# A change to a kernel

A Trainium2 kernel in Tile. Each change is traced through the code before it is run; then its result is given, and at the end why.

## The inputs

From the reference program:

~~~python
D_MODEL = 1024
BATCH = 1
SEQ = 1024
DEPTH = 1
N_MEM = 256
MIX_WIDTH = D_MODEL
DA_WIDTH = MIX_WIDTH // 2
CV_WIDTH = MIX_WIDTH - DA_WIDTH
DA_HEADS = 4
DA_VDIM = DA_WIDTH // DA_HEADS
DA_QKDIM = DA_VDIM // 2
ROT_DIM = DA_QKDIM // 4
ROPE_THETA = 500000.0
Q_BLOCK = 128
CV_KERNEL = 31
X_HEADS = 4
X_HEAD_DIM = D_MODEL // X_HEADS
D_FF = 2816
FFN_KERNEL = 3
EPS = 1e-6
Q_COLS = DA_HEADS * 2 * DA_QKDIM
K_COLS = DA_HEADS * 2 * DA_QKDIM
V_COLS = DA_HEADS * DA_VDIM
CV_COLS = 2 * CV_WIDTH
IN_COLS = Q_COLS + K_COLS + V_COLS + CV_COLS
kernel_name = "hybrid_diffattn_conformer_convffn_block"
_drawn_inputs = setup_inputs
def setup_inputs(seed: int = 0) -> dict:
    key = jax.random.key(seed)
    ks = jax.random.split(key, 24)
    f32 = jnp.float32
    def nrm(k, shape, scale):
        return jax.random.normal(k, shape, f32) * scale
    def gain(k, shape):
        return 1.0 + 0.02 * jax.random.normal(k, shape, f32)
    L = DEPTH
    return {
        "x": jax.random.normal(ks[0], (BATCH, SEQ, D_MODEL), f32),
        "mem": jax.random.normal(ks[1], (BATCH, N_MEM, D_MODEL), f32),
        "positions": jnp.broadcast_to(jnp.arange(SEQ, dtype=jnp.int32), (BATCH, SEQ)),
        "norm_mix_g": gain(ks[2], (L, D_MODEL)),
        "w_in": nrm(ks[3], (L, D_MODEL, IN_COLS), D_MODEL ** -0.5),
        "lam_q1": nrm(ks[4], (L, DA_QKDIM), 0.1),
        "lam_k1": nrm(ks[5], (L, DA_QKDIM), 0.1),
        "lam_q2": nrm(ks[6], (L, DA_QKDIM), 0.1),
        "lam_k2": nrm(ks[7], (L, DA_QKDIM), 0.1),
        "subln_g": gain(ks[8], (L, DA_VDIM)),
        "cv_dw_w": nrm(ks[9], (L, CV_KERNEL, CV_WIDTH), CV_KERNEL ** -0.5),
        "cv_dw_b": nrm(ks[10], (L, CV_WIDTH), 0.02),
        "cv_ln_g": gain(ks[11], (L, CV_WIDTH)),
        "cv_ln_b": nrm(ks[12], (L, CV_WIDTH), 0.02),
        "w_out": nrm(ks[13], (L, MIX_WIDTH, D_MODEL), MIX_WIDTH ** -0.5),
        "norm_cross_g": gain(ks[14], (L, D_MODEL)),
        "norm_mem_g": gain(ks[15], (L, D_MODEL)),
        "w_cq": nrm(ks[16], (L, D_MODEL, D_MODEL), D_MODEL ** -0.5),
        "w_ckv": nrm(ks[17], (L, D_MODEL, 2 * D_MODEL), D_MODEL ** -0.5),
        "w_co": nrm(ks[18], (L, D_MODEL, D_MODEL), D_MODEL ** -0.5),
        "norm_ffn_g": gain(ks[19], (L, D_MODEL)),
        "w_up": nrm(ks[20], (L, D_MODEL, 2 * D_FF), D_MODEL ** -0.5),
        "ffn_dw_w": nrm(ks[21], (L, FFN_KERNEL, 2 * D_FF), FFN_KERNEL ** -0.5),
        "w_down": nrm(ks[22], (L, D_FF, D_MODEL), D_FF ** -0.5),
        "norm_final_g": gain(ks[23], (D_MODEL,)),
    }
def setup_inputs(seed=0):
    import zlib
    import numpy as np
    out = dict(_drawn_inputs(seed))
    spreads = {}
    factors = {'lam_k1': 3.477,
     'lam_q2': 3.695,
     'subln_g': 5.307,
     'cv_dw_b': 3.702,
     'cv_ln_g': 6.04,
     'cv_ln_b': 7.25,
     'norm_cross_g': 8.0,
     'norm_mem_g': 8.0,
     'norm_ffn_g': 4.362,
     'norm_final_g': 2.909}
    for name, (base, spread) in spreads.items():
        noise = np.random.default_rng([zlib.crc32(name.encode()), seed]).standard_normal(out[name].shape)
        drawn = base * np.exp(spread * noise) if base else spread * noise
        out[name] = __import__('jax').numpy.asarray(drawn.astype(out[name].dtype))
    for name, factor in factors.items():
        out[name] = (out[name] * factor).astype(out[name].dtype)
    return out
~~~

## The kernel

This version passes the check below.

~~~python
import math
from contextlib import ExitStack
import concourse.bass as bass
import concourse.tile as tile
from concourse import mybir
from concourse.masks import make_identity
from concourse._compat import with_exitstack
F32 = mybir.dt.float32
F32R = mybir.dt.float32r
BF16 = mybir.dt.bfloat16
I32 = mybir.dt.int32
AF = mybir.ActivationFunctionType
ALU = mybir.AluOpType
AX = mybir.AxisListType
PSUM = bass.MemoryType.PSUM
DRAM = bass.MemoryType.DRAM
P = 128
S = 1024
D = 1024
KT = D // P
NB = S // P
HALF = 512
N_MEM = 256
NH = 4
DV = 128
QK = 64
CV_K = 31
XH = 4
XD = 256
FT = 22
EPS = 1e-6
LAM_INIT = 0.8 - 0.6 * math.exp(-0.3 * 0)
NEG = -1.0e30
MAGIC = 1.5 * 2.0 ** 23
_COLS = {}
_n = 0
for _name, _w in (("g_mix", 8), ("g_cross", 8), ("g_mem", 8), ("g_ffn", 8), ("g_fin", 8), ("cv_b", 4),
                  ("ln_g", 4), ("ln_b", 4), ("subln", 1), ("taps", 4 * CV_K), ("ftaps", 44 * 3)):
    _COLS[_name] = (_n, _w)
    _n += _w
NVEC = _n
def _turn_parts(c):
    f = c - math.floor(c)
    a = math.floor(f * 4096.0) / 4096.0
    b = math.floor((f - a) * 2.0 ** 24) / 2.0 ** 24
    return a, b, f - a - b
@with_exitstack
def hybrid_block_kernel(ctx: ExitStack, tc: tile.TileContext, xT, memT, pos, vecs, lams, ropec,
                        wi, wo, wq, wkv, wc, wu, wd, outT):
    nc = tc.nc
    cp = ctx.enter_context(tc.tile_pool(name="cp", bufs=1))
    pq = ctx.enter_context(tc.tile_pool(name="pq", bufs=8))
    pt = ctx.enter_context(tc.tile_pool(name="pt", bufs=26))
    pw = ctx.enter_context(tc.tile_pool(name="pw", bufs=2))
    sm_ = ctx.enter_context(tc.tile_pool(name="sm", bufs=2))
    big = ctx.enter_context(tc.tile_pool(name="big", bufs=2, space=PSUM))
    bank_scope = ExitStack()
    bank = [bank_scope.enter_context(tc.tile_pool(name="bank", bufs=4, space=PSUM))]
    dr = ctx.enter_context(tc.tile_pool(name="dr", bufs=1, space=DRAM))
    cnt = [0]
    def nm(s):
        cnt[0] += 1
        return f"{s}_{cnt[0]}"
    def R():
        return pt.tile([P, S], F32R, tag="t", name=nm("r"))
    def Q(dt=F32):
        return pq.tile([P, S], dt, tag="q", name=nm("q"))
    def T(dt=F32):
        return pt.tile([P, S], dt, tag="t", name=nm("t"))
    def BIG():
        return big.tile([P, S], F32, tag="big", name=nm("big"))
    def BK():
        return bank[0].tile([P, HALF], F32, tag="bk", name=nm("bk"))
    def small(w, tag="s", bufs=4):
        return sm_.tile([P, w], F32, tag=f"{tag}{w}", name=nm("s"), bufs=bufs)
    def halfT(dt=F32):
        return sm_.tile([P, HALF], dt, tag="half", name=nm("half"), bufs=5)
    def ACC():
        return sm_.tile([P, S], F32, tag="acc", name=nm("acc"), bufs=1)
    def f(ap):
        return ap.bitcast(F32)
    ident = cp.tile([P, P], F32, name="ident")
    make_identity(nc, ident)
    identb = cp.tile([P, P], BF16, name="identb")
    nc.vector.tensor_copy(out=identb, in_=ident)
    maskb = cp.tile([P, P], BF16, name="maskb")
    nc.gpsimd.memset(maskb, 0.0)
    nc.gpsimd.affine_select(out=maskb, in_=maskb, pattern=[[-1, P]], compare_op=ALU.is_ge,
                            fill=NEG, base=0, channel_multiplier=1)
    ones = cp.tile([P, 1], F32, name="ones")
    nc.vector.memset(ones, 1.0)
    mhalf = cp.tile([P, 8], F32, name="mhalf")
    nc.vector.memset(mhalf, -0.5)
    vec = cp.tile([P, NVEC], F32, name="vec")
    warm = cp.tile([P, HALF], BF16, name="warm")
    nc.vector.memset(warm, 1.0)
    act0 = cp.tile([P, 1], F32, name="act0")
    nc.scalar.activation(act0, ones, AF.Square)
    wps = BK()
    for _ in range(9):
        nc.tensor.matmul(wps, warm[:, :P], warm, start=True, stop=True)
    def vcol(name, i=0):
        o, w = _COLS[name]
        return vec[:, o + i:o + i + 1]
    def w4(w, i):
        return w[i].rearrange("p k m -> p (k m)")
    seq = []
    in_order = [16, 12, 0, 1, 17, 13, 2, 3, 18, 14, 4, 5, 6, 7, 19, 15, 8, 9, 10, 11]
    for m in in_order:
        seq.append(("in", m, w4(wi, m), "r"))
    for m in range(16):
        seq.append(("kv", m, w4(wkv, m), "r"))
    for m in range(8):
        seq.append(("out", m, w4(wo, m), "r"))
    for m in range(8):
        seq.append(("cq", m, w4(wq, m), "r"))
    for m in range(8):
        seq.append(("co", m, w4(wc, m), "r"))
    ffn_order = []
    done = 0
    for p_ in range(FT):
        ffn_order.append(("up", p_))
        if p_ >= 2 and p_ % 2 == 0 and p_ < FT - 3:
            ffn_order.append(("dn", done))
            done += 2
    FIN = list(range(done, FT))
    for kind, p_ in ffn_order:
        if kind == "up":
            seq.append(("up", p_, w4(wu, p_), "r"))
            seq.append(("up", FT + p_, w4(wu, FT + p_), "r"))
        else:
            seq.append(("dn", p_, wd[p_], "rd"))
            seq.append(("dn", p_ + 1, wd[p_ + 1], "rd"))
    for p_ in FIN:
        seq.append(("dn", p_, wd[p_], "rd"))
    index = {(a, b): i for i, (a, b, _, _) in enumerate(seq)}
    prepped = {}
    wpos = [0]
    loaded = []
    def load_w():
        kind, m, src, mode = seq[wpos[0]]
        wpos[0] += 1
        raw = pw.tile([P, S], F32, tag="raw", name=nm("raw"), bufs=3)
        nc.sync.dma_start(out=raw, in_=src)
        loaded.append((kind, m, mode, raw))
    def split_w():
        kind, m, mode, raw = loaded.pop(0)
        if mode == "rd":
            hi, lo = R(), R()
        else:
            hi = pw.tile([P, S], F32R, tag="whi", name=nm("whi"), bufs=2)
            lo = pw.tile([P, S], F32R, tag="wlo", name=nm("wlo"), bufs=2)
        nc.scalar.copy(out=hi, in_=raw)
        nc.vector.tensor_tensor(out=lo, in0=raw, in1=f(hi), op=ALU.subtract)
        prepped[(kind, m)] = (hi, lo)
    def need(kind, m, ahead=None):
        if ahead is None:
            ahead = 1
        i = index[(kind, m)]
        while wpos[0] <= min(i + ahead, len(seq) - 1):
            load_w()
            split_w()
        return prepped.pop((kind, m))
    def mm3(out, w, x, start, stop):
        (wh, wl), (xh, xl) = w, x
        nc.tensor.matmul(out, wh, xl, start=start, stop=False)
        nc.tensor.matmul(out, wl, xh, start=False, stop=False)
        nc.tensor.matmul(out, wh, xh, start=False, stop=stop)
    def hs(h):
        return slice(h * HALF, (h + 1) * HALF)
    def bs(b):
        return slice(b * P, (b + 1) * P)
    def proj(w, xs, ks=None, kmajor=True):
        ks = list(range(KT)) if ks is None else list(ks)
        ps = BIG()
        loops = [(k, h) for k in ks for h in range(2)] if kmajor else [(k, h) for h in range(2) for k in ks]
        for k, h in loops:
            mm3(ps[:, hs(h)], (w[0][:, bs(k)], w[1][:, bs(k)]), xs(k, h), k == ks[0], k == ks[-1])
        return ps
    def split(src, hi, lo, scale=None):
        if scale is None:
            nc.scalar.copy(out=hi, in_=src)
            nc.vector.tensor_tensor(out=lo, in0=src, in1=f(hi), op=ALU.subtract)
        else:
            nc.scalar.mul(hi, src, scale)
            nc.vector.scalar_tensor_tensor(out=lo, in0=src, scalar=scale, in1=f(hi), op0=ALU.mult, op1=ALU.subtract)
    def rstd(src, n, dim):
        t = small(n)
        nc.vector.tensor_scalar(out=t, in0=src, scalar1=1.0 / dim, scalar2=EPS, op0=ALU.mult, op1=ALU.add)
        r = small(n)
        nc.gpsimd.tensor_tensor(out=r, in0=t, in1=mhalf[:, :n], op=ALU.pow)
        return r
    def stats(acc, blocks, dim):
        ps = BK()
        n = len(blocks)
        for i, tb in enumerate(blocks):
            nc.tensor.matmul(ps[:, i:i + 1], acc[:, bs(tb)], ones, start=True, stop=True)
        return rstd(ps[:, :n], n, dim)
    def bcast(out, r, n):
        for tb in range(n):
            nc.tensor.matmul(out[:, bs(tb)], r[:, tb:tb + 1].to_broadcast([P, P]), ident, start=True, stop=True)
    def square_into(acc, src, first, sl=slice(0, S)):
        if first:
            nc.scalar.activation(acc[:, sl], src, AF.Square)
        else:
            w = sl.stop - sl.start
            sq = T() if w == S else halfT()
            nc.scalar.activation(sq[:, :w], src, AF.Square)
            nc.vector.tensor_tensor(out=acc[:, sl], in0=acc[:, sl], in1=sq[:, :w], op=ALU.add)
    nc.sync.dma_start(out=vec, in_=vecs)
    xr = []
    for k in range(KT):
        t = Q()
        if k == 0:
            kind, m, src, mode = seq[0]
            wpos[0] = 1
            raw = pw.tile([P, S], F32, tag="raw", name=nm("raw"), bufs=3)
            loaded.append((kind, m, mode, raw))
            for h in range(2):
                nc.sync.dma_start(out=t[:, hs(h)], in_=xT[bs(k), hs(h)])
                nc.sync.dma_start(out=raw[:, hs(h)], in_=src[:, hs(h)])
        else:
            nc.sync.dma_start(out=t, in_=xT[bs(k), :])
        xr.append(t)
        if k == 1:
            load_w()
    lamt = sm_.tile([P, HALF], F32, tag="half", name="lamt", bufs=5)
    nc.sync.dma_start(out=lamt[:, :256].rearrange("p (a b) -> p a b", a=4), in_=lams.partition_broadcast(P))
    post = cp.tile([P, 64], I32, name="post")
    nc.sync.dma_start(out=post, in_=bass.AP(tensor=pos.tensor, offset=pos.offset, ap=[[0, 8], [64, 16], [1, 64]]))
    rc = cp.tile([P, 1], F32, name="rc")
    nc.sync.dma_start(out=rc, in_=ropec)
    xs = []
    for k in range(KT):
        hi, lo = R(), R()
        if k == 0:
            _, m, _, raw = loaded.pop(0)
            whi = pw.tile([P, S], F32R, tag="whi", name=nm("whi"), bufs=2)
            wlo = pw.tile([P, S], F32R, tag="wlo", name=nm("wlo"), bufs=2)
            for h in range(2):
                split(xr[k][:, hs(h)], hi[:, hs(h)], lo[:, hs(h)], scale=vcol("g_mix", k))
                split(raw[:, hs(h)], whi[:, hs(h)], wlo[:, hs(h)])
            prepped[("in", m)] = (whi, wlo)
        else:
            last_split = nc.scalar.mul(hi, xr[k], vcol("g_mix", k))
            nc.vector.scalar_tensor_tensor(out=lo, in0=xr[k], scalar=vcol("g_mix", k), in1=f(hi),
                                           op0=ALU.mult, op1=ALU.subtract)
        xs.append((hi, lo))
        if k == 1:
            split_w()
        if k == 3:
            after = last_split
    rxb = T()
    def xs_in(k, h):
        return xs[k][0][:, hs(h)], xs[k][1][:, hs(h)]
    bg = []
    def run_bg(n):
        with tc.high_priority(offset=-500):
            while n > 0 and bg:
                g = bg.pop(0)
                if next(g, StopIteration) is not StopIteration:
                    bg.append(g)
                    n -= 1
    cvx = ExitStack()
    cv = cvx.enter_context(tc.tile_pool(name="cv", bufs=1)).tile([P, 4, S], F32, name="cv")
    po = cvx.enter_context(tc.tile_pool(name="po", bufs=3))
    def conv31(ct, src):
        o, _ = _COLS["taps"]
        def tap(j):
            return vec[:, o + ct * CV_K + j:o + ct * CV_K + j + 1]
        a = cv[:, ct]
        nc.vector.tensor_scalar(out=a, in0=src, scalar1=tap(CV_K - 1), scalar2=vcol("cv_b", ct), op0=ALU.mult, op1=ALU.add)
        yield
        for d in range(1, CV_K):
            nc.vector.scalar_tensor_tensor(out=a[:, d:], in0=src[:, :S - d], scalar=tap(CV_K - 1 - d), in1=a[:, d:],
                                           op0=ALU.mult, op1=ALU.add)
            yield
    def rope_tables():
        n = 64
        cnt_ = [0]
        scr = T()
        def t_(dt=F32):
            cnt_[0] += 1
            return scr[:, (cnt_[0] - 1) * n:cnt_[0] * n]
        def rnd(src, scale, dst):
            nc.vector.tensor_scalar(out=dst, in0=src, scalar1=scale, scalar2=MAGIC, op0=ALU.mult, op1=ALU.add)
            nc.vector.tensor_scalar(out=dst, in0=dst, scalar1=-MAGIC, scalar2=None, op0=ALU.add)
        ang = t_()
        nc.vector.tensor_copy(out=ang, in_=post)
        nc.vector.tensor_scalar(out=ang, in0=ang, scalar1=rc, scalar2=None, op0=ALU.mult)
        acc_a, acc_b, r_ = t_(), t_(), t_()
        nc.vector.memset(acc_a, 0.0)
        nc.vector.memset(acc_b, 0.0)
        tail = t_()
        nc.vector.memset(tail, 0.0)
        for e in (20, 10, 0):
            ca, cb, cc = _turn_parts(2.0 ** e / (2.0 * math.pi))
            rnd(ang, 2.0 ** -e, r_)
            nc.vector.scalar_tensor_tensor(out=ang, in0=r_, scalar=-(2.0 ** e), in1=ang, op0=ALU.mult, op1=ALU.add)
            nc.vector.scalar_tensor_tensor(out=acc_a, in0=r_, scalar=ca, in1=acc_a, op0=ALU.mult, op1=ALU.add)
            nc.vector.scalar_tensor_tensor(out=acc_b, in0=r_, scalar=cb, in1=acc_b, op0=ALU.mult, op1=ALU.add)
            nc.vector.scalar_tensor_tensor(out=tail, in0=r_, scalar=cc, in1=tail, op0=ALU.mult, op1=ALU.add)
            yield
        nc.vector.scalar_tensor_tensor(out=tail, in0=ang, scalar=1.0 / (2.0 * math.pi), in1=tail, op0=ALU.mult, op1=ALU.add)
        rnd(acc_a, 1.0, r_)
        nc.vector.tensor_tensor(out=acc_a, in0=acc_a, in1=r_, op=ALU.subtract)
        nc.vector.tensor_tensor(out=acc_b, in0=acc_b, in1=tail, op=ALU.add)
        nc.vector.tensor_tensor(out=acc_a, in0=acc_a, in1=acc_b, op=ALU.add)
        yield
        res = []
        for shift in (0.0, 0.25):
            u = t_()
            nc.vector.tensor_scalar(out=u, in0=acc_a, scalar1=shift, scalar2=None, op0=ALU.add)
            rnd(u, 1.0, r_)
            nc.vector.tensor_tensor(out=u, in0=u, in1=r_, op=ALU.subtract)
            nc.vector.tensor_scalar(out=u, in0=u, scalar1=2.0 * math.pi, scalar2=3.1415925, op0=ALU.mult, op1=ALU.min)
            nc.vector.tensor_scalar(out=u, in0=u, scalar1=-3.1415925, scalar2=None, op0=ALU.max)
            res.append(u)
            yield
        sn, cs, ns = t_(), t_(), t_()
        nc.scalar.activation(sn, res[0], AF.Sin)
        nc.scalar.activation(cs, res[1], AF.Sin)
        nc.vector.tensor_scalar(out=ns, in0=sn, scalar1=-1.0, scalar2=None, op0=ALU.mult)
        tab = dr.tile([3, 8, S], F32, name="tab")
        flat = tab.rearrange("a f (g t) -> a (f g) t", g=16)
        nc.gpsimd.dma_start(out=flat[0], in_=ns)
        nc.gpsimd.dma_start(out=flat[1], in_=sn)
        nc.gpsimd.dma_start(out=flat[2], in_=cs)
        yield
        nc.gpsimd.dma_start(out=cos_t.rearrange("p t -> p t"), in_=tab[2:3].to_broadcast([16, 8, S]))
        nc.gpsimd.dma_start(out=sin_t.rearrange("p t -> p t"),
                            in_=tab[0:2].rearrange("a f t -> (a f) t").unsqueeze(0).to_broadcast([8, 16, S]))
        yield
    cos_t, sin_t = T(), T()
    bg.append(rope_tables())
    SWAP = [j ^ 8 for j in range(32)]
    def rope(tiles):
        r = T()
        for h in range(NH):
            nc.scalar.dma_start(out=r[h * 32:(h + 1) * 32, :], in_=tiles[h][48:80, :])
        sw = T()
        nc.vector.stream_shuffle(out=sw, in_=r, mask=SWAP)
        nc.vector.tensor_tensor(out=r, in0=r, in1=cos_t, op=ALU.mult)
        nc.vector.tensor_tensor(out=sw, in0=sw, in1=sin_t, op=ALU.mult)
        nc.vector.tensor_tensor(out=r, in0=r, in1=sw, op=ALU.add)
        for h in range(NH):
            nc.scalar.dma_start(out=tiles[h][48:80, :], in_=r[h * 32:(h + 1) * 32, :])
    neglam = cp.tile([P, 1], F32, name="neglam")
    lp = lamt[:, 256:384].rearrange("p (a b) -> p a b", a=2)
    lv = lamt[:, :256].rearrange("p (a b) -> p a b", a=4)
    le = cp.tile([P, 2], F32, name="le")
    nc.vector.tensor_tensor(out=lp, in0=lv[:, 0:4:2, :], in1=lv[:, 1:4:2, :], op=ALU.mult)
    nc.vector.tensor_reduce(out=le, in_=lp, axis=AX.X, op=ALU.add)
    nc.scalar.activation(le, le, AF.Exp)
    nc.vector.tensor_tensor(out=neglam, in0=le[:, 1:2], in1=le[:, 0:1], op=ALU.subtract)
    nc.vector.tensor_scalar(out=neglam, in0=neglam, scalar1=-LAM_INIT, scalar2=None, op0=ALU.add)
    g08 = cp.tile([P, 1], F32, name="g08")
    nc.vector.tensor_scalar(out=g08, in0=vcol("subln"), scalar1=1.0 - LAM_INIT, scalar2=None, op0=ALU.mult)
    rx = None
    qk = [None] * 8
    def gate(c, ps):
        sg = T()
        nc.vector.tensor_tensor(out=sg, in0=ps, in1=rxb, op=ALU.mult)
        nc.scalar.activation(sg, sg, AF.Sigmoid)
        nc.vector.tensor_tensor(out=sg, in0=sg, in1=rxb, op=ALU.mult)
        return sg
    def gated(c, ps, sg):
        nc.vector.tensor_tensor(out=sg, in0=ps, in1=sg, op=ALU.mult)
        bg.append(conv31(c, sg))
    def qk_out(m, parts):
        t = Q()
        for sl, ps in parts:
            nc.vector.scalar_tensor_tensor(out=t[:, sl], in0=ps, scalar=1.0 / math.sqrt(QK) if m < 4 else 1.0,
                                           in1=rxb[:, sl], op0=ALU.mult, op1=ALU.mult)
        qk[m] = t
    NBG = 6
    with tc.manual_schedule(engines={mybir.EngineType.PE}):
        w, w2 = need("in", 16), need("in", 12, 0)
        ps, ps2 = BIG(), BIG()
        for k in range(KT):
            for p_, w_ in ((ps, w), (ps2, w2)):
                for h in range(2):
                    mm3(p_[:, hs(h)], (w_[0][:, bs(k)], w_[1][:, bs(k)]), xs_in(k, h), k == 0, k == KT - 1)
        acc = ACC()
        with tc.issue_after(after.ins):
            for k in range(KT):
                square_into(acc, xr[k], k == 0)
        w = need("in", 0)
        ps3 = [BK(), BK()]
        for k in range(KT):
            for h in range(2):
                mm3(ps3[h], (w[0][:, bs(k)], w[1][:, bs(k)]), xs_in(k, h), k == 0, k == KT - 1)
            if k == 1:
                rx = stats(acc, range(NB), D)
            if k == 3:
                for h in range(2):
                    b = BK()
                    bcast(b, rx[:, 4 * h:4 * h + 4], 4)
                    nc.scalar.copy(out=rxb[:, hs(h)], in_=b)
    gated(0, ps2, gate(0, ps))
    qk_out(0, [(hs(0), ps3[0]), (hs(1), ps3[1])])
    sg = None
    for m in in_order[3:16]:
        w = need("in", m)
        ps = proj(w, xs_in)
        if m >= 16:
            sg = gate(m - 16, ps)
        elif m >= 12:
            gated(m - 12, ps, sg)
        else:
            qk_out(m, [(slice(0, S), ps)])
            if m % 4 == 3:
                rope(qk[m - 3:m + 1])
        run_bg(NBG)
    vsb = [T() for _ in range(4)]
    def vproj(h):
        w = need("in", 8 + h)
        ps = proj(w, xs_in)
        vt = [halfT(), halfT()]
        for half in range(2):
            nc.scalar.copy(out=vt[half], in_=ps[:, hs(half)])
        for half in range(2):
            b = BK()
            for i in range(4):
                nc.tensor.transpose(b[:, bs(i)], vt[half][:, bs(i)], ident)
            for i in range(4):
                tb = half * 4 + i
                nc.scalar.mul(vsb[tb // 2][:, (tb % 2) * HALF + h * P:][:, :P], b[:, bs(i)], rx[:, tb:tb + 1])
    kv_dr = dr.tile([XH, 2, P, S], F32, name="kv_dr")
    kvc = {}
    def kcols(k):
        return slice((k % 4) * N_MEM, (k % 4 + 1) * N_MEM)
    def mem_prep():
        memr = []
        for j in range(2):
            t = pw.tile([P, S], F32, tag="raw", name=nm("memr"), bufs=3)
            nc.sync.dma_start(out=t.rearrange("p (k t) -> p k t", k=4),
                              in_=memT[j * 512:(j + 1) * 512].rearrange("(k p) t -> p k t", p=P))
            memr.append(t)
        sq = ACC()
        nc.scalar.activation(sq, memr[0], AF.Square)
        for half in range(2):
            t = halfT()
            nc.scalar.activation(t, memr[1][:, hs(half)], AF.Square)
            nc.vector.tensor_tensor(out=sq[:, hs(half)], in0=sq[:, hs(half)], in1=t, op=ALU.add)
        for k in range(KT):
            nc.scalar.mul(memr[k // 4][:, kcols(k)], memr[k // 4][:, kcols(k)], vcol("g_mem", k))
        yield
        mss = BK()
        for tb in range(2):
            for j in range(4):
                nc.tensor.matmul(mss[:, tb:tb + 1], sq[:, j * N_MEM + tb * P:][:, :P], ones, start=j == 0, stop=j == 3)
        rmem = rstd(mss[:, :2], 2, D)
        mgh, mgl = [R() for _ in range(2)], [R() for _ in range(2)]
        for j in range(2):
            split(memr[j], mgh[j], mgl[j])
        yield
        mb_ps = BK()
        bcast(mb_ps, rmem, 2)
        rmb = sm_.tile([P, N_MEM], F32, tag="rmb", name="rmb", bufs=1)
        nc.scalar.copy(out=rmb, in_=mb_ps[:, :N_MEM])
        kvc.update(mg=(mgh, mgl), r=rmem, rb=rmb)
        yield
    def mem_kv(u):
        mgh, mgl = kvc["mg"]
        kf = halfT()
        kt = R()
        ps = MB()
        for ct in range(2):
            w = need("kv", 2 * u + ct)
            for k in range(KT):
                mm3(ps[:, ct * N_MEM:(ct + 1) * N_MEM], (w[0][:, bs(k)], w[1][:, bs(k)]),
                    (mgh[k // 4][:, kcols(k)], mgl[k // 4][:, kcols(k)]), k == 0, k == KT - 1)
                if k % 2 == 1:
                    yield 0.65
        if u < 4:
            rmb = kvc["rb"]
            nc.vector.tensor_tensor(out=kf.rearrange("p (c t) -> p c t", c=2), in0=ps.rearrange("p (c t) -> p c t", c=2),
                                    in1=rmb.unsqueeze(1).to_broadcast([P, 2, N_MEM]), op=ALU.mult)
        else:
            nc.scalar.copy(out=kf, in_=ps)
        if u < 4:
            split(kf, kt[:, hs(0)], kt[:, hs(1)])
            nc.gpsimd.dma_start(out=kv_dr[u % 4, u // 4], in_=f(kt))
        else:
            lanes.append(mem_turn(u, kf, kt))
    def mem_turn(u, kf, kt):
        rmem = kvc["r"]
        yield
        yield
        b = TB()
        for j in range(2):
            for ct in range(2):
                nc.tensor.transpose(b[:, bs(2 * j + ct)], kf[:, bs(2 * ct + j)], ident)
        for j in range(2):
            c = slice(j * N_MEM, (j + 1) * N_MEM)
            nc.scalar.mul(kt[:, c], b[:, c], rmem[:, j:j + 1])
        for j in range(2):
            c = slice(j * N_MEM, (j + 1) * N_MEM)
            nc.vector.scalar_tensor_tensor(out=kt[:, HALF + c.start:HALF + c.stop], in0=b[:, c], scalar=rmem[:, j:j + 1],
                                           in1=f(kt[:, c]), op0=ALU.mult, op1=ALU.subtract)
        nc.gpsimd.dma_start(out=kv_dr[u % 4, u // 4], in_=f(kt))
        yield
    yatt = [None] * NH
    s0 = {}
    avs = {}
    busy = [False]
    def scores(u, c):
        h, qb = u["h"], u["qb"]
        nk = (qb + 1) * P
        rows = slice(64 * c, 64 * c + 64)
        ps = u["ps"][c]
        for n0 in range(0, nk, HALF):
            n1 = min(n0 + HALF, nk)
            nc.tensor.matmul(ps[:, n0:n1], qk[h][rows, bs(qb)], qk[4 + h][rows, n0:n1], start=True, stop=n1 < nk)
        nc.tensor.matmul(ps[:, nk - P:nk], identb, maskb, start=False, stop=True)
    def maxima(u, c):
        nk = (u["qb"] + 1) * P
        src = u["ps"][c][:, :nk] if c is not None else u["both"].rearrange("p (s k) -> p s k", s=2)[:, :, :nk]
        out = u["nmx"][:, c:c + 1] if c is not None else u["nmx"]
        nc.vector.tensor_reduce(out=out, in_=src, axis=AX.X, op=ALU.max, negate=True)
    def expo(u, c):
        nk = (u["qb"] + 1) * P
        nc.scalar.activation(u["p"][c], u["ps"][c][:, :nk], AF.Exp, bias=u["nmx"][:, c:c + 1],
                             accum_out=u["sums"][:, c:c + 1])
    def start_unit(h, qb):
        nk = (qb + 1) * P
        if (h, qb // 4) not in s0:
            s0[(h, qb // 4)] = small(4, "s0", 4)
        u = {"h": h, "qb": qb, "sums": small(2, "sums", 6), "nmx": small(2, "nmx", 6)}
        if nk <= HALF:
            both = BIG()
            t = T()
            u.update(both=both, ps=[both[:, hs(0)], both[:, hs(1)]], p=[t[:, :nk], t[:, HALF:HALF + nk]])
        else:
            u.update(both=None, ps=[None, None], p=[None, None])
        return u
    def combine(u):
        h, qb = u["h"], u["qb"]
        rs, cf = small(2, "rs", 6), small(1, "cf", 6)
        nc.vector.reciprocal(out=rs, in_=u["sums"])
        nc.gpsimd.tensor_scalar(out=cf, in0=u["sums"][:, 0:1], scalar1=neglam, scalar2=rs[:, 1:2],
                                op0=ALU.mult, op1=ALU.mult)
        nc.gpsimd.tensor_copy(out=s0[(h, qb // 4)][:, qb % 4:qb % 4 + 1], in_=rs[:, 0:1])
        nc.vector.scalar_tensor_tensor(out=u["p"][0], in0=u["p"][1], scalar=cf, in1=u["p"][0],
                                       op0=ALU.mult, op1=ALU.add)
    def turn(u, part):
        qb = u["qb"]
        if part == 0:
            u["at"] = T()
        j0 = 4 * part
        n = min(4, qb + 1 - j0)
        if n <= 0:
            return
        b = TB()
        for j in range(n):
            nc.tensor.transpose(b[:, bs(j)], u["p"][0][:, bs(j0 + j)], ident)
        nc.scalar.copy(out=u["at"][:, j0 * P:(j0 + n) * P], in_=b[:, :n * P])
    obuf = {}
    def weigh(u):
        h, qb = u["h"], u["qb"]
        key = (h, qb // 4)
        if key not in obuf:
            obuf[key] = [po.tile([P, HALF], F32, tag="o", name=nm("o")), small(4, "ss", 3), 0]
        o, ss, _ = obuf[key]
        av = TB()[:, :P]
        for j in range(qb + 1):
            nc.tensor.matmul(av, u["at"][:, bs(j)], vsb[j // 2][:, (j % 2) * HALF + h * P:][:, :P],
                             start=j == 0, stop=j == qb)
        c = qb % 4
        nc.scalar.copy(out=o[:, bs(c)], in_=av)
        junk = po.tile([P, P], F32, tag="junk", name=nm("junk"), bufs=2)
        nc.scalar.activation(junk, av, AF.Square, accum_out=ss[:, c:c + 1])
        obuf[key][2] += 1
        if obuf[key][2] == 4:
            lanes.append(sub_norm(h, qb // 4))
    def sub_norm(h, half):
        o, ss, _ = obuf.pop((h, half))
        r0 = s0[(h, half)]
        r1 = small(4, "r1", 2)
        nc.gpsimd.tensor_tensor(out=r1, in0=r0, in1=r0, op=ALU.mult)
        nc.gpsimd.tensor_tensor(out=ss, in0=ss, in1=r1, op=ALU.mult)
        nc.gpsimd.tensor_scalar(out=ss, in0=ss, scalar1=1.0 / DV, scalar2=EPS, op0=ALU.mult, op1=ALU.add)
        nc.gpsimd.tensor_tensor(out=ss, in0=ss, in1=mhalf[:, :4], op=ALU.pow)
        nc.gpsimd.tensor_tensor(out=r1, in0=ss, in1=r0, op=ALU.mult)
        nc.vector.tensor_tensor(out=o.rearrange("p (b d) -> p b d", b=4), in0=o.rearrange("p (b d) -> p b d", b=4),
                                in1=r1.unsqueeze(2).to_broadcast([P, 4, P]), op=ALU.mult)
        yield
        if yatt[h] is None:
            yatt[h] = (R(), R())
        for _ in range(4):
            yield
        b = TB()
        for i in range(4):
            nc.tensor.transpose(b[:, bs(i)], o[:, bs(i)], ident)
        split(b, yatt[h][0][:, hs(half)], yatt[h][1][:, hs(half)], scale=g08)
        yield
    yconv = [None] * 4
    normed = [0]
    def conv_in(tb):
        b = TB()
        for ct in range(4):
            nc.tensor.transpose(b[:, bs(ct)], cv[:, ct, bs(tb)], ident)
        dst = halfT()
        nc.scalar.copy(out=dst, in_=b)
        yield
        st = small(6, "bst", 3)
        nc.vector.bn_stats(out=st, in_=dst)
        mv = small(2, "bmv", 3)
        nc.vector.bn_aggr(out=mv, in_=st)
        r, nb = small(1, "cr", 3), small(1, "nb", 3)
        nc.gpsimd.tensor_scalar(out=r, in0=mv[:, 1:2], scalar1=EPS, scalar2=None, op0=ALU.add)
        nc.gpsimd.tensor_tensor(out=r, in0=r, in1=mhalf[:, :1], op=ALU.pow)
        nc.gpsimd.tensor_scalar(out=nb, in0=mv[:, 0:1], scalar1=r, scalar2=-1.0, op0=ALU.mult, op1=ALU.mult)
        nc.scalar.activation(dst, dst, AF.Identity, scale=r, bias=nb)
        for _ in range(3):
            yield
        b = TB()
        for ct in range(4):
            nc.tensor.transpose(b[:, bs(ct)], dst[:, bs(ct)], ident)
        for ct in range(4):
            if ct < 2:
                nc.vector.tensor_scalar(out=cv[:, ct, bs(tb)], in0=b[:, bs(ct)], scalar1=vcol("ln_g", ct),
                                        scalar2=vcol("ln_b", ct), op0=ALU.mult, op1=ALU.add)
            else:
                nc.scalar.activation(cv[:, ct, bs(tb)], b[:, bs(ct)], AF.Identity, scale=vcol("ln_g", ct), bias=vcol("ln_b", ct))
        normed[0] += 1
        yield
    def conv_act():
        for ct in range(4):
            nc.scalar.activation(cv[:, ct], cv[:, ct], AF.Silu)
            hi, lo = R(), R()
            nc.scalar.copy(out=hi, in_=cv[:, ct])
            nc.vector.tensor_tensor(out=lo, in0=cv[:, ct], in1=f(hi), op=ALU.subtract)
            yconv[ct] = (hi, lo)
            yield
    prep = mem_prep()
    for h in range(NH):
        vproj(h)
        if h >= 1:
            next(prep)
        run_bg(NBG)
    bank_scope.close()
    abank_scope = ExitStack()
    abank = abank_scope.enter_context(tc.tile_pool(name="abank", bufs=1, space=PSUM))
    def TB():
        return abank.tile([P, HALF], F32, tag="tb", name=nm("tb"), bufs=3)
    def MB():
        return abank.tile([P, HALF], F32, tag="mb", name=nm("mb"), bufs=1)
    lanes = []
    def advance():
        for g in list(lanes):
            if next(g, StopIteration) is StopIteration:
                lanes.remove(g)
    fillers = []
    credit = [0.0]
    def fill(t):
        credit[0] += t
        while credit[0] > 0 and fillers:
            d = next(fillers[0], None)
            if d is None:
                fillers.pop(0)
                break
            credit[0] -= d
        if not fillers:
            credit[0] = 0.0
    def own(u, o, w):
        t = 0.0
        if u:
            t += (u[1] + 1) * 0.427 + 0.1
        if o:
            t += (o[1] + 1) * 0.107
        if w:
            t += (w[1] + 1) * 0.213
        return t
    QBS = [7, 0, 6, 1, 5, 2, 4, 3]
    plan = [(h, qb) for h in range(NH) for qb in QBS]
    n = len(plan)
    units = []
    run_bg(1000)
    fillers += [mem_kv(i) for i in range(8)]
    conv_next = 0
    acted = False
    CSTEP, CEVERY = 12, 1.5
    T0, T1, TS = 4.5, 4.5, 8
    LT, LW = 2, 3
    with tc.manual_schedule(engines={mybir.EngineType.PE}):
        for step in range(n + LW):
            pick = lambda i: plan[i] if 0 <= i < n else None
            rest = max(0.0, (T0 if step < TS else T1) - own(pick(step), pick(step - LT), pick(step - LW)))
            o = units[step - LT] if 0 <= step - LT < n else None
            wu_ = units[step - LW] if 0 <= step - LW < n else None
            u = None
            if step < n:
                u = start_unit(*plan[step])
                units.append(u)
                if u["both"] is not None:
                    scores(u, 0)
                    scores(u, 1)
                    maxima(u, None)
                else:
                    u["ps"][0] = BIG()
                    scores(u, 0)
                    maxima(u, 0)
            if 0 <= step - 1 < n:
                combine(units[step - 1])
            if wu_:
                weigh(wu_)
            if u:
                if u["both"] is not None:
                    expo(u, 0)
                    expo(u, 1)
                else:
                    u["p"][0] = T()[:, :(u["qb"] + 1) * P]
                    expo(u, 0)
            fill(rest / 3)
            advance()
            if o:
                turn(o, 0)
            fill(rest / 3)
            if u and u["both"] is None:
                u["ps"][1] = BIG()
                scores(u, 1)
                maxima(u, 1)
                u["p"][1] = T()[:, :(u["qb"] + 1) * P]
                expo(u, 1)
            advance()
            fill(rest / 3)
            if o:
                turn(o, 1)
            if step >= CSTEP + conv_next * CEVERY and conv_next < NB:
                lanes.append(conv_in(conv_next))
                conv_next += 1
            if step >= n and normed[0] == NB and not acted:
                acted = True
                lanes.append(conv_act())
        while lanes or fillers or conv_next < NB or not acted:
            if conv_next < NB:
                lanes.append(conv_in(conv_next))
                conv_next += 1
            elif normed[0] == NB and not acted:
                acted = True
                lanes.append(conv_act())
            fill(2.0)
            advance()
    abank_scope.close()
    bank[0] = ctx.enter_context(tc.tile_pool(name="bank2", bufs=4, space=PSUM))
    def xs_out(k, h):
        if k < 4:
            return yatt[k][0][:, hs(h)], yatt[k][1][:, hs(h)]
        return yconv[k - 4][0][:, hs(h)], yconv[k - 4][1][:, hs(h)]
    h_dr = dr.tile([KT, P, S], F32, name="h_dr")
    hn = []
    acc = ACC()
    two = [BIG(), BIG()]
    ws = [need("out", 0, 0), need("out", 1, 0)]
    for ks in ([4, 5, 6, 7], [0, 1, 2, 3]):
        for m in range(2):
            for k in ks:
                for h in range(2):
                    mm3(two[m][:, hs(h)], (ws[m][0][:, bs(k)], ws[m][1][:, bs(k)]), xs_out(k, h), k == 4, k == 3)
    for m in range(8):
        res = Q()
        nc.scalar.dma_start(out=res, in_=xT[bs(m), :])
        if m < 2:
            ps = two[m]
        else:
            ps = proj(need("out", m), xs_out)
        hh = Q()
        nc.vector.tensor_tensor(out=hh, in0=ps, in1=res, op=ALU.add)
        hi, lo = R(), R()
        split(hh, hi, lo, scale=vcol("g_cross", m))
        hn.append((hi, lo))
        nc.scalar.dma_start(out=h_dr[m], in_=hh)
        if m == 0:
            nc.scalar.activation(acc, hh, AF.Square)
        else:
            sq = Q()
            nc.scalar.activation(sq, hh, AF.Square)
            nc.vector.tensor_tensor(out=acc, in0=acc, in1=sq, op=ALU.add)
    cvx.close()
    p2 = ctx.enter_context(tc.tile_pool(name="p2", bufs=5))
    def T2(dt=F32):
        return p2.tile([P, S], dt, tag="t2", name=nm("t2"))
    def xs_cq(k, h):
        return hn[k][0][:, hs(h)], hn[k][1][:, hs(h)]
    ot = {}
    cq = {}
    kvt = {}
    rcs = small(NB, "rcs", 1)
    def cross_q(m):
        w = need("cq", m)
        ps = proj(w, xs_cq)
        hd, ct = m // 2, m % 2
        if ct == 0:
            for half in range(2):
                cq[(hd, half)] = (T2(F32R), T2(F32R)) if half == 0 else (Q(F32R), Q(F32R))
        for half in range(2):
            hi, lo = cq[(hd, half)]
            split(ps[:, hs(half)], hi[:, hs(ct)], lo[:, hs(ct)])
    def kv_load(hd, j):
        if hd < XH:
            kvt[(hd, j)] = Q(F32R)
            nc.sync.dma_start(out=f(kvt[(hd, j)]), in_=kv_dr[hd, j])
    def cross_soft(hd, half):
        ps = BIG()
        hi, lo = cq.pop((hd, half))
        kt = kvt[(hd, 0)]
        for i in range(4):
            o = ps[:, i * N_MEM:(i + 1) * N_MEM]
            for ct in range(2):
                c = slice(ct * HALF + i * P, ct * HALF + (i + 1) * P)
                mm3(o, (hi[:, c], lo[:, c]),
                    (kt[:, ct * N_MEM:(ct + 1) * N_MEM], kt[:, HALF + ct * N_MEM:HALF + (ct + 1) * N_MEM]), ct == 0, ct == 1)
        r = rcs[:, 4 * half:4 * half + 4]
        mx, sums, rs = small(4, "cmx", 3), small(4, "csm", 3), small(4, "crs", 3)
        nc.vector.tensor_reduce(out=mx, in_=ps.rearrange("p (h k) -> p h k", h=4), axis=AX.X, op=ALU.max, negate=True)
        nc.vector.tensor_tensor(out=mx, in0=mx, in1=r, op=ALU.mult)
        p_ = T()
        for i in range(4):
            c = slice(i * N_MEM, (i + 1) * N_MEM)
            nc.scalar.activation(p_[:, c], ps[:, c], AF.Exp, scale=r[:, i:i + 1], bias=mx[:, i:i + 1],
                                 accum_out=sums[:, i:i + 1])
        nc.vector.reciprocal(out=rs, in_=sums)
        pv = p_.rearrange("p (h k) -> p h k", h=4)
        nc.vector.tensor_tensor(out=pv, in0=pv, in1=rs.unsqueeze(2).to_broadcast([P, 4, N_MEM]), op=ALU.mult)
        return p_
    def cross_turn(p_):
        th, tl = R(), R()
        for mb in range(2):
            b = BK()
            for i in range(4):
                nc.tensor.transpose(b[:, bs(i)], p_[:, i * N_MEM + mb * P:][:, :P], ident)
            split(b, th[:, hs(mb)], tl[:, hs(mb)])
        return th, tl
    def cross_pv(hd, half, th, tl):
        oh, ol = R(), R()
        vt = kvt[(hd, 1)]
        for d in range(2):
            b = BK()
            for mb in range(2):
                c = slice(mb * XD + d * P, mb * XD + (d + 1) * P)
                mm3(b, (vt[:, c], vt[:, HALF + c.start:HALF + c.stop]), (th[:, hs(mb)], tl[:, hs(mb)]), mb == 0, mb == 1)
            split(b, oh[:, hs(d)], ol[:, hs(d)])
        ot[(hd, half)] = (oh, ol)
    def xs_co(k, h):
        hi, lo = ot[(k // 2, h)]
        return hi[:, hs(k % 2)], lo[:, hs(k % 2)]
    def co_part(ps, w, ks):
        for k in ks:
            for h in range(2):
                mm3(ps[:, hs(h)], (w[0][:, bs(k)], w[1][:, bs(k)]), xs_co(k, h), k == 0, k == KT - 1)
    cunits = [(hd, half) for hd in range(XH) for half in range(2)]
    soft, turned = {}, {}
    kv_load(0, 0)
    with tc.manual_schedule(engines={mybir.EngineType.PE}):
        wco, co = [], []
        for j in range(10):
            if j < 8:
                cross_q(j)
            if j % 2 == 0 and j > 0:
                kv_load(j // 2 - 1, 1)
                kv_load(j // 2, 0)
            if j == 1:
                rcx = stats(acc, range(NB), D)
                nc.vector.tensor_scalar(out=rcs, in0=rcx, scalar1=1.0 / math.sqrt(XD), scalar2=None, op0=ALU.mult)
            if j >= 2:
                soft[j - 2] = cross_soft(*cunits[j - 2])
            if j == 9:
                wco += [need("co", 0), need("co", 1, 0)]
                co.append(BIG())
                co_part(co[0], wco[0], range(4))
            if j == 8:
                turned[j - 3] = cross_turn(soft.pop(j - 3))
            if j >= 4:
                cross_pv(*cunits[j - 4], *turned.pop(j - 4))
            if j >= 3 and j != 8:
                turned[j - 3] = cross_turn(soft.pop(j - 3))
        co.append(BIG())
        co_part(co[0], wco[0], range(4, 6))
        turned[7] = cross_turn(soft.pop(7))
        cross_pv(*cunits[6], *turned.pop(6))
        co_part(co[1], wco[1], range(6))
        cross_pv(*cunits[7], *turned.pop(7))
        co_part(co[0], wco[0], range(6, 8))
        co_part(co[1], wco[1], range(6, 8))
    h2 = []
    hf = []
    acc = ACC()
    for m in range(8):
        ps = proj(need("co", m), xs_co) if m > 1 else co[m]
        hh = Q()
        hi, lo = R(), R()
        for half in range(2):
            res = halfT()
            nc.scalar.dma_start(out=res, in_=h_dr[m][:, hs(half)])
            nc.vector.tensor_tensor(out=hh[:, hs(half)], in0=ps[:, hs(half)], in1=res, op=ALU.add)
            split(hh[:, hs(half)], hi[:, hs(half)], lo[:, hs(half)], scale=vcol("g_ffn", m))
            square_into(acc, hh[:, hs(half)], m == 0, hs(half))
        h2.append(hh)
        hf.append((hi, lo))
    def xs_up(k, h):
        return hf[k][0][:, hs(h)], hf[k][1][:, hs(h)]
    rfb = ACC()
    def tapped(m, first):
        w = need("up", m, {2 * FT - 1: 2, 2 * FT - 2: 1}.get(m, 3 if m >= FT and (m - FT) % 2 == 0 else 1))
        ps = proj(w, xs_up)
        if first:
            rf = stats(acc, range(NB), D)
            for h in range(2):
                b = BK()
                bcast(b, rf[:, 4 * h:4 * h + 4], 4)
                nc.scalar.copy(out=rfb[:, hs(h)], in_=b)
        up = T2()
        nc.vector.tensor_tensor(out=up, in0=ps, in1=rfb, op=ALU.mult)
        o, _ = _COLS["ftaps"]
        tp = [vec[:, o + m * 3 + j:o + m * 3 + j + 1] for j in range(3)]
        t = T2()
        nc.scalar.mul(t, up, tp[2])
        for d in (1, 2):
            nc.vector.scalar_tensor_tensor(out=t[:, d:], in0=up[:, :S - d], scalar=tp[2 - d], in1=t[:, d:],
                                           op0=ALU.mult, op1=ALU.add)
        return t
    zt = {}
    def up_pair(p_):
        g = tapped(p_, p_ == 0)
        v = tapped(FT + p_, False)
        nc.scalar.activation(g, g, AF.Silu)
        nc.vector.tensor_tensor(out=g, in0=g, in1=v, op=ALU.mult)
        hi, lo = R(), R()
        split(g, hi, lo)
        zt[p_] = (hi, lo)
    def down(c):
        ws = [need("dn", c), need("dn", c + 1)]
        zs = [zt.pop(c), zt.pop(c + 1)]
        for m in range(8):
            ps = BIG()
            for i in range(2):
                for h in range(2):
                    mm3(ps[:, hs(h)], (ws[i][0][:, bs(m)], ws[i][1][:, bs(m)]),
                        (zs[i][0][:, hs(h)], zs[i][1][:, hs(h)]), i == 0, i == 1)
            nc.vector.tensor_tensor(out=h2[m], in0=h2[m], in1=ps, op=ALU.add)
    def final():
        ws, zs = {}, {}
        acc = ACC()
        def evac(m, b, sl):
            nc.vector.tensor_tensor(out=h2[m][:, sl], in0=h2[m][:, sl], in1=b, op=ALU.add)
            square_into(acc, h2[m][:, sl], m == 0, sl)
        def factor(sl):
            return stats(acc, range(sl.start // P, sl.stop // P), D)
        def spread(sl, r):
            rb = BK()
            bcast(rb, r, (sl.stop - sl.start) // P)
            return rb
        def write(sl, rb):
            w = sl.stop - sl.start
            g = S // w
            for m0 in range(0, 8, g):
                o = T()
                for i in range(g):
                    nc.vector.scalar_tensor_tensor(out=o[:, i * w:(i + 1) * w], in0=h2[m0 + i][:, sl], scalar=vcol("g_fin", m0 + i),
                                                   in1=rb[:, :w], op0=ALU.mult, op1=ALU.mult)
                (nc.sync if (m0 // g) % 2 == 0 else nc.scalar).dma_start(
                    out=outT[m0 * P:(m0 + g) * P, sl].rearrange("(i p) t -> p i t", p=P),
                    in_=o.rearrange("p (i t) -> p i t", i=g))
        def part(sl, i, m, b):
            c = FIN[i]
            mm3(b, (ws[c][0][:, bs(m)], ws[c][1][:, bs(m)]), (zs[c][0][:, sl], zs[c][1][:, sl]), i == 0, i == len(FIN) - 1)
        b0, b1 = BIG(), BIG()
        banks = [b0[:, hs(0)], b0[:, hs(1)], b1[:, hs(0)], b1[:, hs(1)], BK(), BK(), BK(), BK()]
        sl = hs(0)
        for i, c in enumerate(FIN):
            ws[c] = need("dn", c, 1)
            zs[c] = zt.pop(c)
            for m in range(8):
                part(sl, i, m, banks[m])
        for m in range(8):
            evac(m, banks[m], sl)
        late = sl
        for sl in (slice(HALF, HALF + 256), slice(HALF + 256, S)):
            for m in range(8):
                b = BK() if m % 2 else BIG()
                b = b[:, :256]
                for i in range(len(FIN)):
                    part(sl, i, m, b)
                evac(m, b, sl)
                if m == 4:
                    r = factor(late)
                if m == 7:
                    rb = spread(late, r)
            write(late, rb)
            late = sl
        write(late, spread(late, factor(late)))
    for kind, p_ in ffn_order:
        if kind == "up":
            up_pair(p_)
        else:
            down(p_)
    final()
def kernel(**inputs):
    import numpy as _np
    import concourse.bacc as _bacc
    import concourse.tile as _tile
    from concourse import mybir as _mybir
    from concourse.bass_utils import run_bass_kernel_spmd as _run
    I = {k: _np.asarray(v) for k, v in inputs.items()}
    def mtiles(w):
        K, M = w.shape
        return w.reshape(K // P, P, M // P, P).transpose(2, 1, 0, 3)
    def cols(v):
        return v.reshape(-1, P).T
    per = []
    for h in range(NH):
        per += [h * P + d for d in list(range(16, 64)) + list(range(16))]
        per += [h * P + 64 + d for d in range(64)]
    w_in = I["w_in"][0]
    w_in = _np.concatenate([w_in[:, :512][:, per], w_in[:, 512:1024][:, per], w_in[:, 1024:]], axis=1)
    vecs = _np.concatenate([
        cols(I["norm_mix_g"][0]), cols(I["norm_cross_g"][0]), cols(I["norm_mem_g"][0]), cols(I["norm_ffn_g"][0]),
        cols(I["norm_final_g"]), cols(I["cv_dw_b"][0]), cols(I["cv_ln_g"][0]), cols(I["cv_ln_b"][0]),
        cols(I["subln_g"][0]),
        I["cv_dw_w"][0].T.reshape(4, P, CV_K).transpose(1, 0, 2).reshape(P, -1),
        I["ffn_dw_w"][0].T.reshape(44, P, 3).transpose(1, 0, 2).reshape(P, -1),
    ], axis=1)
    freq = (500000.0 ** (-_np.arange(0, 16, 2) / 16.0)).astype(_np.float32)
    arr = {
        "xT": I["x"][0].T,
        "memT": I["mem"][0].T,
        "pos": I["positions"][0],
        "vecs": vecs,
        "lams": _np.stack([I["lam_q1"][0], I["lam_k1"][0], I["lam_q2"][0], I["lam_k2"][0]]),
        "ropec": _np.repeat(freq, 16).reshape(P, 1),
        "wi": mtiles(w_in),
        "wo": mtiles(I["w_out"][0]),
        "wq": mtiles(I["w_cq"][0]),
        "wkv": mtiles(I["w_ckv"][0]),
        "wc": mtiles(I["w_co"][0]),
        "wu": mtiles(I["w_up"][0]),
        "wd": I["w_down"][0].reshape(FT, P, D),
    }
    nc = _bacc.Bacc("TRN2", target_bir_lowering=False, num_devices=1)
    arrays, args = {}, {}
    for name, a in arr.items():
        a = _np.ascontiguousarray(a)
        arrays[f"in_{name}_dram"] = a
        args[name] = nc.dram_tensor(f"in_{name}_dram", a.shape, _mybir.dt.from_np(a.dtype), kind="ExternalInput").ap()
    args["outT"] = nc.dram_tensor("out_0_dram", (D, S), F32, kind="ExternalOutput").ap()
    with _tile.TileContext(nc, schedule_with_timeline_sim=True) as tc:
        hybrid_block_kernel(tc, **args)
    r = _run(nc, [arrays], core_ids=[0])
    return _np.ascontiguousarray(r.results[0]["out_0_dram"].T)[None]
~~~

## The check

Each version is built for the chip and then run in the instruction-level simulator with its race detector on. The run must end, and the outputs must be finite and agree with the reference within bounds. A version can fail by a data race, a semaphore race, a deadlock, NaN or inf, wrong values, a read of memory that it has not written, or a refusal by the build. The simulator fills memory that was never written with NaN and refuses most reads of bytes that still belong to an earlier tile. Tile gives a tile its slot at its first write; tiles of one tag take their slots in the order in which the code first writes them, while other ready work may be reordered; a deadlock over slots is found when the kernel is built.

## Change 1, to the kernel above

~~~diff
--- before.py
+++ after.py
@@ -146,7 +146,7 @@
     def split_w():
         kind, m, mode, raw = loaded.pop(0)
         if mode == "rd":
-            hi, lo = R(), R()
+            hi, lo = R(), Q(F32R)
         else:
             hi = pw.tile([P, S], F32R, tag="whi", name=nm("whi"), bufs=2)
             lo = pw.tile([P, S], F32R, tag="wlo", name=nm("wlo"), bufs=2)
@@ -629,7 +629,7 @@
     def conv_act():
         for ct in range(4):
             nc.scalar.activation(cv[:, ct], cv[:, ct], AF.Silu)
-            hi, lo = R(), R()
+            hi, lo = R(), Q(F32R)
             nc.scalar.copy(out=hi, in_=cv[:, ct])
             nc.vector.tensor_tensor(out=lo, in0=cv[:, ct], in1=f(hi), op=ALU.subtract)
             yconv[ct] = (hi, lo)
~~~

### Trace

1. The diff, hunk by hunk.
   - `split_w`, `mode == "rd"`: `lo` changes from `R()` (pool `pt`, tag "t", 26 slots) to `Q(F32R)` (pool `pq`, tag "q", 8 slots). `hi` stays in "t".
   - `conv_act`: for four values of `ct`, `lo` makes the same move from "t" to "q".
   - Shapes stay [128, 1024] at 4 bytes. No PSUM bank, index or hand-written semaphore is touched.

2. Operand legality. `Q(F32R)` yields `pq.tile([P, S], dt, tag="q")`, a form the cross stage already uses in `kvt[(hd, j)] = Q(F32R)`. The VectorE `tensor_tensor` writes an SBUF tile and TensorE reads it as weight or moving operand. The dtype equals that of `R()`, so the tile keeps its 4 KiB per partition. Neither pool grows, so no space sum moves.

3. Slot model for tag "q". Is reuse strictly cyclic, or by free slot? Tag "t" holds 16 `xs` tiles until the last input projection, while `rxb`, seven squares, the rope scratch, four gates and the rope tiles pass through its 26 slots. A strict cycle would come back to a live `xs` tile, so a freed slot must be usable by the next tile in order. What matters is the number of live tiles.

4. Hunk 2, before the tiles. The "q" sequence is 8 `xr`, then 8 `qk`, then the four new `lo`. `conv_act` is appended only under `step >= n` or in the drain loop. The last `scores` call sits at step 31 (n = 32), so no `qk` read is left in later code. Each `qk` pair frees after its head's scores, and the four `lo` find slots.

5. Hunk 2, after the tiles. `xs_out` reads `yconv[k - 4][1]` up to `proj` for m = 7, so four slots are held and four remain. Does the loop starve? For m = 0 it takes `res` and `hh`; for m = 1 and later `res`, `hh`, `sq`. `res` frees after the add; `hh` after the split, the store to `h_dr[m]` and the square; `sq` after the add into `acc`. None of these releases needs a later "q" tile, so three live tiles fit in four slots at m = 1, m = 4 and m = 7. The bank of `proj` frees through the same add. This closes.

6. Cross stage. The `yconv` `lo` tiles are released by the m = 7 projection, which precedes `cq` and `kvt` in code and needs none of them. The demand there is as before.

7. Hunk 1, who holds "q" when the first `dn` tile is split? The residual loop runs `hh = Q()` for m = 0..7 and ends each trip with `h2.append(hh)`. Eight trips give eight live tiles, which is every slot of `pq`. Later accesses: `down` does `nc.vector.tensor_tensor(out=h2[m], in0=h2[m], in1=ps, op=ALU.add)`, `final` adds again in `evac`, and `write` reads `h2[m0 + i][:, sl]` for the last 256 columns. No `h2` tile is released before that last `write`.

8. First "rd" trip. `ffn_order` begins up 0, up 1, up 2, dn 0. `need("up", m, ...)` looks ahead, or `need("dn", 0)` comes in `down(0)`; either way `split_w` pops a `dn` entry and executes `hi, lo = R(), Q(F32R)`. Its `lo` is the ninth "q" tile after `h2[0]`..`h2[7]`. Its first write, the VectorE subtract, needs a slot that some `h2[m]` must give up.

9. Can any `h2[m]` give up its slot first? `down(0)` calls `mm3` with `ws[i][1]`, this very `lo`, and its product feeds the add into `h2[m]`. The final reads follow the `FIN` sums, which use further `dn` weights. So `lo` waits for the release of `h2`, and that release waits for the matmul that reads `lo`. Could `lo` be given its slot before `h2`? First writes of one tag follow code order, and `h2` is written first. The ring has no exit.

10. A middle and the last trip confirm it: `dn` 10 and `dn` 21 ask for the same tag with the same eight tiles live. In the code before the change, `lo` drew from tag "t", where `hi` still does.

11. Weighing. Hunk 2 closes: its riskiest point, three short-lived tiles beside four held ones, fits. Hunk 1 asks for a ninth live tile in an eight-slot tag, and the holders cannot end without it. This is certain on every schedule and met while slots are assigned, before any value is computed. The forecast is a slot deadlock, found at the build.

Verdict before the run: it deadlocks (chance of passing: 2 in 100).

### Result

The version deadlocked.

~~~text
DeadlockException: Deadlock detected!
Tile q_1097_6423 (needed by I-6425, InstTensorTensor from kernel.py::154) is waiting for a slot of tag 'q' of pool 'pq' (bufs=8); all of that tag's slots are held by q_1004_5762, q_1015_5836, q_1026_5910, q_1037_5984, q_1048_6058, q_974_5593, q_979_5608, q_993_5688.
Tile big_1111_6527 (needed by I-6528, InstMatmult from kernel.py::166) is waiting for a slot of tag 'big' of pool 'big' (bufs=2); all of that tag's slots are held by big_1109_6499, big_1110_6513.
Tile raw_1131_6739 (needed by I-6740, InstDMACopy from kernel.py::144) is waiting for a slot of tag 'raw' of pool 'pw' (bufs=3); all of that tag's slots are held by raw_1095_6420, raw_1098_6426, raw_1123_6672.
Tile whi_1124_6674 (needed by I-6676, InstTensorCopy from kernel.py::153) is waiting for a slot of tag 'whi' of pool 'pw' (bufs=2); all of that tag's slots are held by whi_1102_6434, whi_1118_6613.
If the tiles on a line above must be live at the same time, raise bufs= for their tag or give some of them another tag.
  line 1048, in kernel: with _tile.TileContext(nc, schedule_with_timeline_sim=True) as tc:
~~~

## Why change 1 failed

Another version passed the same check. Against the failing version:

~~~diff
--- before.py
+++ after.py
@@ -146,7 +146,7 @@
     def split_w():
         kind, m, mode, raw = loaded.pop(0)
         if mode == "rd":
-            hi, lo = R(), Q(F32R)
+            hi, lo = R(), R()
         else:
             hi = pw.tile([P, S], F32R, tag="whi", name=nm("whi"), bufs=2)
             lo = pw.tile([P, S], F32R, tag="wlo", name=nm("wlo"), bufs=2)
~~~

`split_w` in `"rd"` mode runs `hi, lo = R(), Q(F32R)`, so each `dn` weight's low half asks tag "q" of `pq`, `bufs=8`. The residual loop has already kept one `hh = Q()` per trip through `h2.append(hh)`: eight trips, eight slots. The message lists eight holders, and these are they: their numbers step by 5, by 14 and then by 11, as the names drawn in the trips of that loop do.

The waiting tile `q_1097_6423`, needed by an `InstTensorTensor`, is the `lo` of `dn` 0: `kernel.py::154` is the subtract in `split_w`, and the tile's number follows `raw_1095_6420`, with one name between for `hi`. An `h2` tile is released only after the adds in `down` and `evac` and the reads in `write`. Those adds need matmuls that read this `lo`. Holder and waiter therefore wait on each other.

The other three lines are likely consequences. `big_1109_6499` and `big_1110_6513` fit the first two `BIG()` tiles of `down(0)`, so `big_1111_6527` is its third; "raw" and "whi" back up behind unread weights.

The deciding rule, from the message, is that tiles live together must not exceed their tag's `bufs`; the live ranges come from the code. Restoring `hi, lo = R(), R()` puts `lo` back in "t" with 26 slots, and so removes the cycle itself.

On a chip. The build stops while the instructions are being ordered, so no program exists and nothing reaches a chip.

The trace in hindsight. Step 9 decided it, building on step 7's count of eight `h2` tiles and step 8's ninth request; the message shows the same eight holders and one waiter. Recounted: `ffn_order` opens up 0, up 1, up 2, dn 0, and `done` ends at 18, so `dn` 21 is in `FIN`. Step 8 left open which call splits `dn` 0; `need("up", 24)` has an ahead of 3 and reaches `dn` 0 and `dn` 1. The doubt in steps 4 to 6 is settled: the passing version still has `hi, lo = R(), Q(F32R)` in `conv_act` and passes, so four held tiles plus three short-lived ones do fit.

To carry over. When a change moves a tile to another pool's tag, count the tiles of that tag still live at its first write, and check whether any can be released without work that needs the moved tile.
